# A change to a kernel

A Trainium2 kernel in raw Bass. Each change is traced through the code before it is run; then its result is given, and at the end why.

## The inputs

From the reference program:

~~~python
D_MODEL = 2048
BATCH = 1
SEQ = 512
DEPTH = 1
MEM_LEN = 256
EPS = 1e-6
HG_HEADS = 6
HG_DK = 128
HG_DV = 128
HG_WIDTH = HG_HEADS * HG_DK
HG_CHUNK = 64
DIL_GROUPS = ((128, 1), (512, 4), (2048, 16))
DIL_HEADS_PER_GROUP = 4
DIL_HEADS = DIL_HEADS_PER_GROUP * len(DIL_GROUPS)
DIL_HEAD_DIM = 64
DIL_WIDTH = DIL_HEADS * DIL_HEAD_DIM
DIL_QBLOCK = 128
ALIBI_MAX = 8.0
MEM_HEADS = 4
MEM_HEAD_DIM = 128
MEM_WIDTH = MEM_HEADS * MEM_HEAD_DIM
N_BRANCH = 3
MIX_WIDTH = HG_WIDTH + DIL_WIDTH + MEM_WIDTH
N_IN = 5 * HG_WIDTH + 3 * DIL_WIDTH + MEM_WIDTH + N_BRANCH * D_MODEL
PEER_HEADS = 8
PEER_NKEYS = 128
PEER_N_EXPERTS = PEER_NKEYS * PEER_NKEYS
PEER_HALF = 128
PEER_QDIM = 2 * PEER_HALF
PEER_TOPK = 16
PEER_TBLOCK = 64
kernel_name = "hybrid_hgrn2_dilated_mem_peer_encoder"
_drawn_inputs = setup_inputs
def setup_inputs(seed: int = 0) -> dict:
    key = jax.random.key(seed)
    ks = jax.random.split(key, 20)
    f32 = jnp.float32
    def nrm(k, shape, scale):
        return jax.random.normal(k, shape, f32) * scale
    D = D_MODEL
    return {
        "x": nrm(ks[0], (BATCH, SEQ, D), 1.0),
        "mem": nrm(ks[1], (BATCH, MEM_LEN, D), 1.0),
        "g_mix": 1.0 + nrm(ks[2], (DEPTH, D), 0.02),
        "w_in": nrm(ks[3], (DEPTH, D, N_IN), D ** -0.5),
        "b_gate": nrm(ks[4], (DEPTH, N_BRANCH * D), 0.02),
        "lb_fwd_logits": nrm(ks[5], (DEPTH + 1, HG_WIDTH), 0.1),
        "lb_bwd_logits": nrm(ks[6], (DEPTH + 1, HG_WIDTH), 0.1),
        "g_hgrn": 1.0 + nrm(ks[7], (DEPTH, HG_DV), 0.02),
        "w_mem_kv": nrm(ks[8], (DEPTH, D, 2 * MEM_WIDTH), D ** -0.5),
        "g_mem": 1.0 + nrm(ks[9], (DEPTH, D), 0.02),
        "w_up": nrm(ks[10], (DEPTH, MIX_WIDTH, D), MIX_WIDTH ** -0.5),
        "w_out": nrm(ks[11], (DEPTH, D, D), D ** -0.5),
        "g_ffn": 1.0 + nrm(ks[12], (DEPTH, D), 0.02),
        "w_peer_q": nrm(ks[13], (DEPTH, D, PEER_HEADS * PEER_QDIM), D ** -0.5),
        "peer_sub_keys": nrm(ks[14], (DEPTH, 2, PEER_NKEYS, PEER_HALF), PEER_HALF ** -0.5),
        "peer_u": nrm(ks[15], (DEPTH, PEER_N_EXPERTS, D), D ** -0.5),
        "peer_v": nrm(ks[16], (DEPTH, PEER_N_EXPERTS, D), 0.5),
        "g_final": 1.0 + nrm(ks[17], (D,), 0.02),
    }
def setup_inputs(seed=0):
    import zlib
    import numpy as np
    out = dict(_drawn_inputs(seed))
    spreads = {}
    factors = {'b_gate': 5.08, 'g_hgrn': 14.327, 'g_mem': 7.655, 'g_final': 7.988, 'g_ffn': 3.147}
    for name, (base, spread) in spreads.items():
        noise = np.random.default_rng([zlib.crc32(name.encode()), seed]).standard_normal(out[name].shape)
        drawn = base * np.exp(spread * noise) if base else spread * noise
        out[name] = __import__('jax').numpy.asarray(drawn.astype(out[name].dtype))
    for name, factor in factors.items():
        out[name] = (out[name] * factor).astype(out[name].dtype)
    return out
~~~

## The kernel

This version passes the check below. Parts that the changes do not touch are left out, as marked.

~~~python
from contextlib import ExitStack
import concourse.bass as bass
from concourse import mybir
ALU = mybir.AluOpType
ACT = mybir.ActivationFunctionType
F32 = mybir.dt.float32
F32R = mybir.dt.float32r
U32 = mybir.dt.uint32
I32 = mybir.dt.int32
AX_X = mybir.AxisListType.X
P = 128
D = 2048
KT = D // P
T = 512
TT = T // P
# ... lines 16 to 58 left out
PAIRS_FROM = U_1 + U_2 + 2
PAIRS = (NK - PAIRS_FROM) // 2
SEVEN = ["11", "s2", "12", "s3", "s1", "22", "s4"]
TH = T // 2
assert PAIRS % 4 == 0 and 2 * PAIRS_FROM % 4 == 0
assert N_MEM_GATES + DIL_S * N_DIL_GATES + HG * N_HG_GATES == N_GATE
DILATIONS = (1, 4, 16)
REACH = 64
C_ID, C_ONE, C_DM = 0, P, 2 * P
C_SCAN = C_DM + 3 * DMW
C_IOTA = C_SCAN + TT * (P + 1)
C_IO16 = C_IOTA + P
C_SL = C_IO16 + TOPK
NCONST = C_SL + 12
P_MIX, P_MEM, P_FFN, P_FIN = 0, KT, 2 * KT, 3 * KT
P_BG = 4 * KT
P_LBF = P_BG + N_GATE
P_LBB = P_LBF + 2 * HG
P_HG = P_LBB + 2 * HG
NPRM = P_HG + 1
class Steps:
    def __init__(self, sem, names, base=0):
        self.sem, self.names, self.n = sem, list(names), len(names)
        self.where = {s: k + 1 for k, s in enumerate(self.names)}
        self.base, self.next = base, 0
        assert len(self.where) == self.n
    def done(self, instruction, name):
        assert self.names[self.next % self.n] == name, (self.names[self.next % self.n], name)
        self.next += 1
        instruction.then_inc(self.sem, 1)
    def at(self, name, it=0):
        return it * self.n + (self.base + self.where[name])
    def wait(self, eng, name, it=0):
# ... lines 92 to 97 stand in the diff
    dve = ["rcp"]
    if r in (0, 2):
# ... lines 100 to 106 stand in the diff
    for k, (h, tt) in enumerate(u):
        pe += [f"pt{h}{tt}"] + ([f"pv{u[k - 1][0]}{u[k - 1][1]}"] if k else [])
        pe += [f"sc{u[k + 2][0]}{u[k + 2][1]}"] if k + 2 < len(u) else []
    pe += [f"pv{MH - 1}{TT - 1}"]
    dve = [f"vm{h}" for h in range(MH)]
    def steps(names, k):
        return [f"{s}{u[k][0]}{u[k][1]}" for s in names] if k < len(u) else []
    dve += steps(("mx", "nm"), 0) + steps(("mx", "nm"), 1) + steps(("rc", "sp"), 0)
    for k, (h, tt) in enumerate(u):
        dve += steps(("rc", "sp"), k + 1) + [f"ev{h}{tt}"] + ([f"ov{h - 1}"] if h and tt == 0 else [])
        dve += steps(("mx", "nm"), k + 2)
    return pe, dve + [f"ov{MH - 1}"], [f"ex{h}{tt}" for h, tt in u]
PREPARED_AT = [0, 2, 4, 6, 8, 10, 12, 13]
def gathers_at():
    at = {}
    for e in range(P):
        at.setdefault(1 + e if e < HID_BLOCK else 33 + (3 * (e - HID_BLOCK)) // 2, []).append(("act", e))
    for e in range(P):
        at.setdefault(36 + (3 * e) // 2, []).append(("row", e))
    return at
GATHERS = gathers_at()
def rows_added_at(q):
    return [e for what, e in GATHERS.get(q - ROW_LAG, []) if what == "row"]
T_READY = [8, 10, 12]
SCATTERS = [(tt, TOPK * h + k) for h in range(PH) for tt in range(TG) for k in range(TOPK)]
def key_tiles(g, tt):
    return (0, TT) if g == 0 else (tt, tt + 1)
TRIPLES = [(tt, a) for tt in range(TT) for a in range(2)]
def dil_names():
    n = len(TRIPLES)
    def maxima(q):
        return [f"{s}{q}{g}" for g in range(3) for s in ("sm", "mx")] + [f"{s}{q}" for s in ("nm", "mm", "dd")]
    def weights(q):
# ... lines 140 to 168 left out
def topk_names():
# ... lines 170 to 175 left out
    return dve + ["sub", "hi", "lo", "hif", "lof", "eq0", "pr0", "out0", "eq1", "pr1", "out1"]
def encoder_block_kernel(nc, x_t, mem_t, const, level_mask, params, sub_keys_t,
                         w_kv, w_in, w_up, w_out, w_pq, w_u, w_v, out_t):
    ctx = ExitStack()
    with ctx:
        def sb(name, shape, dt=F32):
            return ctx.enter_context(nc.sbuf_tensor(name, shape, dt))
        def sem(name):
            return ctx.enter_context(nc.semaphore(name))
# ... lines 185 to 203 left out
        prm = sb("parameters", [P, NPRM])
# ... lines 205 to 209 left out
        ident = cst[:, C_ID:C_ID + P]
# ... lines 211 to 215 left out
        psum = ctx.enter_context(nc.psum_tensor("banks", [P, 8, T], F32))
        bank = [psum[:, b] for b in range(8)]
# ... lines 218 to 250 left out
        gate_exp = sem("gate_exp")
        gate_soft = sem("gate_soft")
        zeros_made = sem("zeros_made")
        gates_zeroed = sem("gate_matrix_zeroed")
        gates_added = [sem(f"gates_added{t}") for t in range(TG)]
        gelu_out = [sem(f"gelu_out{b}") for b in range(2)]
        residual_in = [sem(f"residual_in{k}") for k in range(TT)]
        gates_read = [sem(f"gate_matrix_in{b}") for b in range(2)]
        gelu_in = [sem(f"gelu_in{b}") for b in range(4)]
        hid_product = sem("hid_product")
        hid_hi = sem("hid_hi")
        hid_lo = sem("hid_lo")
        y_added = sem("y_added")
        result_out = sem("result_out")
        v_moved = [sem(f"v_moved{b}") for b in range(4)]
        sparse_index = sem("sparse_index")
        act_in = [sem(f"act_in{b}") for b in range(P // HID_BLOCK)]
        rows_in = [sem(f"rows_in{b}") for b in range(ROW_BUFS)]
        rows_added = sem("rows_added")
        sparse_saved = sem("sparse_saved")
        sparse_turned = sem("sparse_turned")
        t_step = sem("quarter_sum_step")
        t_hi = sem("quarter_sum_hi")
        t_lo = sem("quarter_sum_lo")
        pair_sum = sem("pair_weight_sum")
        pair_hi = sem("pair_hi")
        pair_lo = sem("pair_lo")
        pair_done = sem("pair_product_done")
        pair_copied = sem("pair_first_product_copied")
        pair_out = sem("pair_result_step")
        pair_gelu = sem("pair_gelu")
        squared = [sem(f"squared{r}") for r in range(4)]
        summed = [sem(f"squares_summed{r}") for r in range(4)]
        norm_constants = sem("norm_constants")
# ... lines 285 to 290 stand in the diff
        hp, hd, ha = (Steps(sem(f"hg_{e}"), n, b) for e, n, b in zip(("pe", "dve", "act"), hg_names(), (0, 1, 0)))
        UP = ["bg", "m1", "m2", "m3", "a1", "a2"]
        up = Steps(sem("merge_dve"), UP, 2 * len(UP))
        tk = Steps(sem("topk_dve"), topk_names(), 1)
        def by_class(v):
            return v.rearrange("p (u s r) -> p r s u", r=4, s=4)
        def in_order(v):
            return v.rearrange("p (r s u) -> p r s u", r=4, s=4)
        def dil_scores(g):
            return bank[2] if g == 0 else bank[3][:, P * (g - 1):P * g]
        def dil_turned(g):
            return bank[4] if g == 0 else bank[7][:, P * (g - 1):P * g]
        def mix_tile(k):
            return early(k) if k < HT else hres if k == KT - 1 else late[:, k - HT]
        def square_slot(r, k, width):
            if k < KT - 1 and r < 2:
                return bank[2 + k % 4][:, 0:width]
            return nsq[:, k % 2, 0:width]
        def square_slots(r):
            return 4 if r < 2 else 2
        def norm_bank(r):
            return bank[7 - r % 2]
        def carve(at, *shape):
            n = 1
            for k in shape:
                n *= k
            assert at + n <= WA, (at, shape)
            v = arena[:, at:at + n]
            names = "abcd"[:len(shape)]
            if len(shape) > 1:
                v = v.rearrange(f"p ({' '.join(names)}) -> p {' '.join(names)}",
                                **{k: s for k, s in zip(names[:-1], shape[:-1])})
            return v
        class Area:
# ... lines 325 to 338 left out
        nrm = a(T)
# ... lines 340 to 414 left out
        for n in ("t2", "t1", "t4"):
            operand_t[n] = [nc.alloc_sbuf_tensor_at(f"{n}_{part}", [P, HT, TH], F32R,
                                                    offset=arena_at + 4 * (a.at + k * HT * TH))
                            for k, part in enumerate(("hi", "lo"))]
# ... lines 419 to 429 left out
        yv = a(KT, T)
# ... lines 431 to 442 left out
        rms = [small[:, 24 + TT * r:24 + TT * r + TT] for r in range(4)]
# ... lines 444 to 468 left out
        def _(sp):
# ... lines 470 to 509 left out
            def stream_values(w, first):
# ... lines 511 to 515 left out
                def residual(part):
                    four = slice(TT * part, TT * part + TT)
                    sp.dma_start(yv[:, four], res_dram[four].rearrange("k p t -> p k t")).then_inc(residual_in[part], 16)
# ... lines 519 to 558 left out
        def _(pool):
# ... lines 560 to 564 left out
            def odd_tiles(r, src, his, lows):
                for k in range(1, KT, 2):
                    norm[r][0].wait(pool, f"hi{k}")
                    odd_low[r].done(nc.gpsimd.tensor_tensor(lows[:, k], src[:, k], his[:, k], ALU.subtract), f"lo{k}")
# ... lines 569 to 577 left out
                    pool.wait_ge(sparse_index, N_INDEX)
                    pool.wait_ge(gates_zeroed, 16 * NK // HT)
                if e % TOPK == 0 and e:
                    pool.wait_ge(gates_added[tt], 16 * e)
                nc.gpsimd.indirect_dma_start(gate_values, bass.IndirectOffsetOnAxis(gate_index[:, tt, e:e + 1], 0),
                                             sel[:, 2, tt, e:e + 1], None, compute_op=ALU.add)\
                    .then_inc(gates_added[tt], 16)
            for tt, e in SCATTERS:
                add_gate(tt, e)
            low_halves(2 * C_V, 2 * C_V + 4)
            act_values = act_dram.rearrange("j i (t o) -> (j i t) o", o=1)
            def gather_act(e):
                if e == 0:
                    pool.wait_ge(sparse_index, N_INDEX)
                    for b in range(2):
                        pool.wait_ge(gelu_out[b], 16 * (NK // 2) + 16)
                nc.gpsimd.indirect_dma_start(act_sparse[:, e:e + 1], None, act_values,
                                             bass.IndirectOffsetOnAxis(act_index[:, e:e + 1], 0))\
                    .then_inc(act_in[e // HID_BLOCK], 16)
            def gather_row(e):
                if e == 0:
                    for b in range(4):
                        pool.wait_ge(v_moved[b], 16 * (2 * NK // 4))
                if e >= ROW_BUFS:
                    pool.wait_ge(rows_added, e - ROW_BUFS + 1)
                nc.gpsimd.indirect_dma_start(rows[:, e % ROW_BUFS], None, v_rows,
                                             bass.IndirectOffsetOnAxis(v_index[:, e:e + 1], 0))\
                    .then_inc(rows_in[e % ROW_BUFS], 16)
            for q in range(2 * NK):
                m = 2 * C_V + 4 + q
                if m < HALVES:
                    pool.wait_ge(w_hi_made, m + 1)
                    nc.gpsimd.tensor_tensor(wlo[m % 4][:], raw[m % 4][:], whi[m % 4][:], ALU.subtract)\
# ... lines 611 to 616 stand in the diff
            def round_half(q, s, first=False):
                act.wait_ge(w_loaded[s], 16 * q + 16)
                if not first:
                    act.wait_ge(half_done, 4 * q + (s - 3))
                A.activation(whi[s][:], raw[s][:], ACT.Copy).then_inc(w_hi_made, 1)
            def ahead(n, i, per, part):
                m = 2 * n + 4 + part
                round_half(i * (per // 2) + m // 4, m % 4)
            def chunk_ready(n, i, per):
                act.wait_ge(half_done, i * (2 * per) + (2 * n + 2))
            for b in range(2):
                act.dma_start(src_mem[:, HT * b:HT * b + HT], mem_t[:, HT * b:HT * b + HT]).then_inc(mem_in[b], 16)
            act.dma_start(cst[:, 0:C_DM], const[:, 0:C_DM]).then_inc(consts_in, 16)
            act.dma_start(prm[:], params).then_inc(consts_in, 16)
            for b in range(2):
                act.dma_start(src_x[:, HT * b:HT * b + HT], x_t[:, HT * b:HT * b + HT]).then_inc(x_in[b], 16)
            act.dma_start(cst[:, C_DM:NCONST], const[:, C_DM:NCONST]).then_inc(masks_in, 16)
            act.dma_start(lmask[:], level_mask).then_inc(masks_in, 16)
            act.sem_inc(acc_free, 2)
            act.sem_inc(acc2_free, 2)
            for s_ in (*gate_out, dil_out, hg_out, *gelu_out):
                act.sem_inc(s_, 16)
            for s_ in (gates_made, score_saved):
                act.sem_inc(s_, 1)
            act.sem_inc(pair_gelu, 3)
            act.sem_inc(pair_copied, 1)
            def square_tile(r, src, k, width):
                n = square_slots(r)
                if k >= n and not (r < 2 and k == KT - 1):
                    act.wait_ge(summed[r], k - n + 1)
                A.activation(square_slot(r, k, width), src[:, k], ACT.Square).then_inc(squared[r], 1)
            def norm_root(r, width):
                act.wait_ge(means, 2 * r + 1)
                if r == 0:
                    act.wait_ge(norm_constants, 2)
                norm[r][0].done(A.activation(rms[r][:, 0:width // P], norm_bank(r)[:, 0:width // P], ACT.Sqrt,
# ... lines 653 to 655 left out
            def norm_hi(r, src, k, out):
                norm[r][1].wait(act, f"xn{k}")
                norm[r][0].done(A.activation(out, src, ACT.Copy), f"hi{k}")
# ... lines 659 to 673 left out
            norm[0][1].wait(act, f"lo{KT - 2}")
            odd_low[0].wait(act, f"lo{KT - 1}")
            for c in range(N_KV):
# ... lines 677 to 680 left out
                A.activation(kvm[:, c], acc[c % 2][:, 0:MEM], ACT.Copy).then_inc(acc_free, 1)
# ... lines 682 to 690 left out
            norm[1][1].wait(act, f"lo{KT - 1}")
            with act.Fori(0, N_MQ // 2) as i:
                for u in range(2):
                    ahead(C_MQ + u, i, 2, 0)
                    chunk_ready(C_MQ + u, i, 2)
                    A.activation(qm[:, 2 * i + u], acc[u][:], ACT.Copy).then_inc(acc_free, 1)
                    ahead(C_MQ + u, i, 2, 1)
            def gate_chunk_out(n, i, per, b, waited):
                act.wait_ge(gate_out[b], waited + 16)
                A.activation(gst[:, b], acc[n % 2][:], ACT.Copy).then_inc(acc_free, 1)
# ... lines 701 to 703 left out
            for h in range(MH):
                for tt in range(TT):
                    u = (h * TT + tt) % 2
                    md.wait(act, f"nm{h}{tt}")
                    ma.done(A.activation(pm[:, u], bank[2 + u][:, 0:MEM], ACT.Exp, bias=mxs[:, 2 + u:3 + u],
                                         scale=float(P) ** -0.5, accum_out=mxs[:, 4 + u:5 + u]), f"ex{h}{tt}")
# ... lines 710 to 724 left out
            for i in range(DIL_S):
                first = C_D + i * N_D
                def exponentials(q):
# ... lines 728 to 730 left out
                    for g in range(3):
                        lo, hi = (P * v for v in key_tiles(g, TRIPLES[q][0]))
                        da.done(A.activation(pd[:, u, g, lo:hi], pd[:, u, g, lo:hi], ACT.Exp, bias=dnm[u][:, g:g + 1],
                                             accum_out=dsum[u][:, g:g + 1]), f"ex{q}{g}")
                for c in range(N_DIL):
# ... lines 736 to 742 left out
                    A.activation(in_order(qkv[:, c // 3, c % 3]), by_class(acc[n % 2]), ACT.Copy,
                                 scale=0.125 if c < 3 else 1.0).then_inc(acc_free, 1)
# ... lines 745 to 747 left out
                for q in range(len(TRIPLES)):
                    for g in range(1, 3):
                        dp.wait(act, f"pt{q}2", i)
                        da.done(A.activation(ptd[:, q % 2, TT - 1 + g], dil_turned(g), ACT.Copy), f"ev{q}{g}")
# ... lines 752 to 771 left out
            def hg_head(p, v, last=False):
# ... lines 773 to 775 left out
                for c in range(N_HGC - 1):
# ... lines 777 to 780 left out
                    if c == 0:
                        hd.wait_iterations(act, i)
                        A.activation(hq, a_[:], ACT.Copy).then_inc(acc_free, 1)
                    elif c == 1:
                        A.activation(hv, a_[:], ACT.Copy).then_inc(acc_free, 1)
# ... lines 786 to 792 left out
                for x in range(2 * N_HG_GATES + 2):
# ... lines 794 to 798 left out
                    if x == 1:
                        chunk_ready(n, p, per)
                        A.activation(hgt, acc[n % 2][:], ACT.Copy)
# ... lines 802 to 807 left out
                    if 0 <= l < 7:
# ... lines 809 to 814 left out
                        ha.done(A.activation(ee[:, :, 0:blk // 2], te[:, :, 0:blk // 2], ACT.Exp, scale=-1.0), f"ee{l}")
                        ha.done(A.activation(ee[:, :, blk // 2:blk], te[:, :, blk // 2:blk], ACT.Exp), f"eo{l}")
                    if x == 8:
                        hd.wait(act, "ts1", i)
                        ha.done(A.activation(hdec, hb[:, :, :, P], ACT.Exp), "dec")
                        for d in range(2):
# ... lines 821 to 824 left out
                            ha.done(A.activation(he[:, 1], ht[:, d], ACT.Exp, scale=-1.0), f"x2{d}")
# ... lines 826 to 848 left out
            def mix_high(k):
# ... lines 850 to 853 left out
                A.activation(xhi[:, k], mix_tile(k), ACT.Copy).then_inc(mix_hi, 1)
# ... lines 855 to 884 left out
            for k in range(KT):
# ... lines 886 to 888 left out
                A.activation(xhi[:, k], merged[:, k], ACT.Copy).then_inc(merged_hi, 1)
# ... lines 890 to 911 left out
            norm[2][1].wait(act, f"lo{KT - 2}")
            odd_low[2].wait(act, f"lo{KT - 1}")
            def save_scores(u, i):
                act.wait_ge(score_done, 2 * i + (u + 1))
                A.activation(scores[:, :, 2 * i + u], bank[2 + u][:].rearrange("p (a b) -> p a b", a=TT), ACT.Copy)\
                    .then_inc(score_saved, 1)
            def query_chunk(u, i):
                chunk_ready(C_PQ + u, i, 2)
                A.activation(qpt[:, u], acc[u][:], ACT.Copy).then_inc(acc2_free, 1)
# ... lines 921 to 957 left out
            def operand_hi(i, u, name):
# ... lines 959 to 967 left out
                A.activation(whi[operand_slot(u, name)][:], operand_source(name), ACT.Copy).then_inc(pair_hi, 1)
# ... lines 969 to 978 left out
            def quarter_sums_hi():
                for k, n in enumerate(("t1", "t2", "t4")):
                    act.wait_ge(t_step, T_READY[k])
                    A.activation(operand_t[n][0][:], summed_t[n][1], ACT.Copy).then_inc(t_hi, 1)
            def third_sum_hi():
                act.wait_ge(half_done, 2 * (C_U + PAIRS_FROM) - 1)
                for k in range(2):
                    A.activation(xhi[:, 4 * k:4 * k + 4, TH:T], t3_parts[k], ACT.Copy).then_inc(t_hi, 1)
# ... lines 987 to 994 left out
            def hidden(s, k, half):
                act.wait_ge(hid_product, 8 * s + (k + 1))
                A.activation(xhi[:, 8 * half + k, 0:TD], products(s)[:, k % 2], ACT.Copy).then_inc(hid_hi, 1)
# ... lines 998 to 1001 left out
            def value_hi(s):
                act.wait_ge(w_loaded[s], 16 * (2 * C_V // 4) + 16)
                act.wait_ge(pair_done, 7 * PAIRS - 3 + s)
                A.activation(whi[s][:], raw[s][:], ACT.Copy).then_inc(w_hi_made, 1)
            def pair(i, u, last=False):
# ... lines 1007 to 1015 left out
                A.activation(first_product, bank[4][:, 0:TH], ACT.Copy).then_inc(pair_copied, 1)
# ... lines 1017 to 1044 left out
                gelu(eg.rearrange("p a b -> p (a b)")[:, TH:3 * TH], eg.rearrange("p a b -> p (a b)")[:, TH:3 * TH])
                act.wait_ge(pair_gelu, 12 * i + (3 * (u + 1) + 3))
                for b in range(2):
                    act.dma_start(act_dram[8 * i + (PAIRS_FROM + 2 * u + b)].rearrange("p (h t) -> p h t", h=2), quads[:, b])                        .then_inc(gelu_out[b], 16)
            with act.Fori(0, PAIRS // 4 - 1) as i:
                for u in range(4):
                    pair(i, u)
            for k in range(4):
                load_gelu(0, k)
            for u in range(4):
                pair(PAIRS // 4 - 1, u, u == 3)
            for r in range(2):
                load_gates(1, r)
            for b in range(2):
                act.wait_ge(gelu_out[b], 16 * (NK // 2) + 16)
            def sub_block(s, par, prepare, more):
                for x in range(KT):
                    if prepare and x in PREPARED_AT:
                        k = PREPARED_AT.index(x)
                        hidden(s + 1, k, 1 - par)
                        if k < 4:
                            load_gelu(s + 1, k + 4)
                        elif more:
                            load_gelu(s + 2, k - 4)
                        if more and k % 4 == 3:
                            load_gates(s + 2, k // 4)
                    m = 2 * C_V + KT * par + x + 4
                    if isinstance(s, int) and s == 15:
                        if x == 0:
                            act.wait_ge(rows_added, P)
                            for c in range(4):
                                A.activation(saved[:, T * c:T * c + T], bank[4 + c], ACT.Copy).then_inc(sparse_saved, 1)
                        if x < KT - 4:
# ... lines 1078 to 1083 stand in the diff
                    else:
                        round_half((s - par) * 4 + m // 4, m % 4)
            with act.Fori(0, 7) as i:
                for par in range(2):
                    sub_block(2 * i + par, par, True, True)
            sub_block(14, 0, True, False)
# ... lines 1090 to 1097 stand in the diff
        def _(dve):
            V = nc.vector
            for s_ in (dd.sem, hd.sem, tk.sem):
                dve.sem_inc(s_, 1)
            dve.sem_inc(up.sem, 2 * len(UP))
            dve.sem_inc(out_read, 2)
            dve.sem_inc(pair_out, 4)
            dve.sem_inc(pair_sum, 4)
            dve.sem_inc(pair_lo, 7)
            V.memset(one_over_d, 1.0 / D).then_inc(norm_constants, 1)
            V.memset(epsilon, EPS).then_inc(norm_constants, 1)
            def sum_tile(r, k, width):
                dve.wait_ge(squared[r], k + 1)
                if k == 0:
                    V.tensor_copy(nrm[:, 0:width], square_slot(r, 0, width)).then_inc(summed[r], 1)
                else:
                    dve.wait_ge(summed[r], k)
                    V.tensor_tensor(nrm[:, 0:width], nrm[:, 0:width], square_slot(r, k, width), ALU.add)\
                        .then_inc(summed[r], 1)
            for k in range(KT - 1):
                sum_tile(0, k, MEM)
            dve.wait_ge(consts_in, 32)
            lgt = prm[:, P_LBF:P_LBF + 24].rearrange("p (d l h) -> p d l h", d=2, l=2)
            sh = lbs[:, 0:24].rearrange("p (d l h) -> p d l h", d=2, l=2)
            ex = lbs[:, 24:48].rearrange("p (d l h) -> p d l h", d=2, l=2)
            mx = lbs[:, 48:60].rearrange("p (d h) -> p d h", d=2)
            sm = lbs[:, 60:72].rearrange("p (d h) -> p d h", d=2)
            count = [0]
            def pause(steps, after, name, it):
                steps.wait(dve, after, it)
                steps.done(V.memset(small[:, 76:77], 0.0), name)
            def link(ins):
                count[0] += 1
                ins.then_inc(lb_dve, 1)
                dve.wait_ge(lb_dve, count[0])
            link(V.tensor_tensor(mx[:, 0], lgt[:, 0, 0], lgt[:, 0, 1], ALU.max))
            link(V.tensor_tensor(mx[:, 1], lgt[:, 1, 0], lgt[:, 1, 1], ALU.max))
            for d in range(2):
                for l in range(2):
                    link(V.tensor_tensor(sh[:, d, l], lgt[:, d, l], mx[:, d], ALU.subtract))
            def norm_rest(r, src, width, gcol, his=None, lows=None):
                na_, nd_ = norm[r]
                b = norm_bank(r)[:, 0:width]
                n = width // P
                na_.wait(dve, "sqrt")
                nd_.done(V.reciprocal(rms[r][:, 0:n], rms[r][:, 0:n]), "rcp")
                dve.wait_ge(means, 2 * r + 2)
# ... lines 1145 to 1151 stand in the diff
                        lo(k - 1)
                if r == 1:
                    dve.wait_ge(half_done, 2 * N_KV)
                    for k in range(KT):
                        lo(k)
            dve.wait_ge(mem_in[0], 16)
            dve.wait_ge(mem_in[1], 16)
            norm_rest(0, src_mem, MEM, P_MEM, mhi, mlo)
            dve.wait_ge(lb_act, 1)
            for d in range(2):
                link(V.tensor_tensor(sm[:, d], ex[:, d, 0], ex[:, d, 1], ALU.add))
            link(V.reciprocal(sm, sm))
            for d in range(2):
                link(V.tensor_tensor(lbt[:, :, 2 * d], ex[:, d, 0], sm[:, d], ALU.mult))
            for d in range(2):
                link(V.tensor_scalar(lbt[:, :, 2 * d + 1], lbt[:, :, 2 * d], -1.0, 1.0, ALU.mult, ALU.add))
            for k in range(KT - 1):
                sum_tile(1, k, T)
            dve.wait_ge(x_in[0], 16)
            dve.wait_ge(x_in[1], 16)
            norm_rest(1, src_x, T, P_MIX, xhi, xlo)
            V.memset(early_b[:], 0.0).then_inc(zeros_made, 1)
            for h in range(MH):
                mp.wait(dve, f"vt{h}")
                md.done(V.tensor_copy(vm[:, :, h, :], bank[4 + h % 2][:, 0:MEM].rearrange("p (a b) -> p a b", a=MT)),
                        f"vm{h}")
            def save_output(h):
                if h >= 2:
                    dve.wait_ge(mem_out[h % 2], 16)
                mp.wait(dve, f"pv{h}{TT - 1}")
                md.done(V.tensor_copy(om[:, h % 2], bank[6 + h % 2][:]), f"ov{h}")
            units = [(h, tt) for h in range(MH) for tt in range(TT)]
            def mem_maximum(k):
# ... lines 1185 to 1227 left out
            table_step(V.tensor_tensor(apart, place, ident, ALU.mult))
# ... lines 1229 to 1242 left out
            for i in range(DIL_S):
# ... lines 1244 to 1251 left out
                def maxima(q):
                    tt, a_ = TRIPLES[q]
                    u = q % 2
                    for g in range(3):
                        lo, hi = (P * v for v in key_tiles(g, tt))
                        dp.wait(dve, f"sc{q}{2 if g else 0}", i)
                        dd.done(V.scalar_tensor_tensor(pd[:, u, g, lo:hi],
                                                       dist[:, g, 3 * P - P * tt + lo:3 * P - P * tt + hi],
# ... lines 1260 to 1262 left out
                        dd.done(V.reduce_max(dmx[u][:, g:g + 1], pd[:, u, g, lo:hi], AX_X), f"mx{q}{g}")
# ... lines 1264 to 1268 left out
                def weights(q):
# ... lines 1270 to 1279 left out
                    for g in range(3):
                        lo, hi = (P * v for v in key_tiles(g, TRIPLES[q][0]))
                        dd.done(V.tensor_scalar(pd[:, u, g, lo:hi], pd[:, u, g, lo:hi], dw[:, g:g + 1], None,
# ... lines 1283 to 1312 left out
            def hg_head(pair, v, last=False):
# ... lines 1314 to 1333 left out
                def level_diff(l):
                    L = LEVELS[l]
                    for d in range(2):
# ... lines 1337 to 1341 left out
                        hd.done(V.tensor_tensor(o, b, ref.unsqueeze(3).broadcast_to([P, TT, P // (2 * L), 2 * L]),
# ... lines 1343 to 1346 left out
                def keep_level(l):
                    hp.wait(dve, f"pl{l}", i)
                    pause(hd, f"cp{l - 1}" if l else "a0", f"wait{l}", i)
                    hd.done(V.copy_predicated(ham, lmask[:, l:l + 1, :].broadcast_to([P, TT, P]),
# ... lines 1351 to 1367 left out
                for d in range(2):
                    ha.wait(dve, "eo6", i)
                    hd.done(V.tensor_tensor(ht[:, d].rearrange("p (a b) -> p a b", a=TT),
                                            hb[:, d, :, 1 - d:P + 1 - d],
                                            hb[:, d, :, P:P + 1].broadcast_to([P, TT, P]), ALU.subtract), f"ts{d}")
# ... lines 1373 to 1411 left out
                hd.done(V.scalar_tensor_tensor(hres, bank[6][:], prm[:, P_HG:P_HG + 1], hr, ALU.mult, ALU.mult), "o1")
# ... lines 1413 to 1425 left out
            bg_v = prm[:, P_BG:P_BG + N_GATE].rearrange("p (b j) -> p b j", b=3)
# ... lines 1427 to 1429 left out
            def merge_tile(u, i, last=False):
# ... lines 1431 to 1438 left out
                if last:
                    V.memset(nrm, 0.0).then_inc(summed[2], 1)
# ... lines 1441 to 1459 left out
            def residual_tile(u, i, last=False):
# ... lines 1461 to 1464 left out
                if not last:
                    dve.wait_ge(squared[2], 2 * i + (u + 1))
                    dve.wait_ge(summed[2], 2 * i + (u + 1))
                    V.tensor_tensor(nrm, nrm, square_slot(2, u, T), ALU.add).then_inc(summed[2], 1)
# ... lines 1469 to 1476 left out
            with dve.Fori(0, PH) as i:
# ... lines 1478 to 1497 left out
                tk.done(V.tensor_tensor(cand, v16[:, :, 0].unsqueeze(3).broadcast_to([P, TT, TOPK, TOPK]),
                                        v16[:, :, 1].unsqueeze(2).broadcast_to([P, TT, TOPK, TOPK]), ALU.add), "cand")
# ... lines 1500 to 1515 left out
                tk.done(V.tensor_tensor(sel[:, 2, :, bass.ds(TOPK * i, TOPK)], best,
                                        best[:, :, 0:1].broadcast_to([P, TT, TOPK]), ALU.subtract), "sub")
                tk.wait(dve, "Ib3", i)
                tk.done(V.tensor_scalar(phi, pos, 4, None, ALU.logical_shift_right), "hi")
                tk.done(V.tensor_scalar(plo, pos, 15, None, ALU.bitwise_and), "lo")
                tk.wait(dve, "lo", i)
                tk.done(V.tensor_copy(phif, phi), "hif")
                tk.done(V.tensor_copy(plof, plo), "lof")
                for p, f in ((0, phif), (1, plof)):
                    tk.wait(dve, "lof", i)
                    tk.done(V.tensor_tensor(
                        eq.rearrange("p a b c -> p (a b) c"), f.rearrange("p a b -> p (a b)").unsqueeze(2).broadcast_to([P, TT * TOPK, TOPK]),
                        iota16.unsqueeze(1).broadcast_to([P, TT * TOPK, TOPK]), ALU.is_equal), f"eq{p}")
                    tk.wait(dve, f"eq{p}", i)
                    tk.done(V.tensor_tensor(eq2, eq, i16f[:, :, p].unsqueeze(2).broadcast_to([P, TT, TOPK, TOPK]),
# ... lines 1531 to 1539 left out
            V.tensor_tensor(e, e, brcp.unsqueeze(2).broadcast_to([P, TT * PH, TOPK]), ALU.mult).then_inc(gate_soft, 1)
# ... lines 1541 to 1543 left out
            index_step(1, V.tensor_tensor(hid_sparse, ident, iota, ALU.mult))
# ... lines 1545 to 1624 left out
            def pair(i, u, last=False, between=lambda: None):
# ... lines 1626 to 1642 left out
                add(z6_c11, first_product.unsqueeze(1).broadcast_to([P, 2, TH]), both(5))
# ... lines 1644 to 1653 left out
                add(z75, z6_c11[:, 0:1].broadcast_to([P, 2, TH]), both(6))
# ... lines 1655 to 1703 left out
            for s in range(16):
                for x in range(KT):
# ... lines 1706 to 1713 left out
                    if s == 15 and x == 0:
                        dve.wait_ge(sparse_turned, 1)
                        for k in range(KT):
                            ins = V.tensor_tensor(yv[:, k, TD:T], yv[:, k, TD:T],
# ... lines 1718 to 1720 left out
                    V.tensor_tensor(yv[:, x, 0:TD], yv[:, x, 0:TD], bank[x % 4][:, 0:TD], ALU.add).then_inc(y_added, 1)
# ... lines 1722 to 1727 left out
            norm_rest(3, yv, T, P_FIN)
        @block.tensor
        def _(pe):
            M = nc.tensor
            def pe_loop(first, end):
                return nc.Fori(first, end, engines=bass.OrderedEngineSet([mybir.EngineType.PE]), hint_back_edge=True)
            def half(m, s, out, tiles, k0, first, last, his=xhi, los=xlo, ready=None, width=T):
                pe.wait_ge(w_lo_made, m + 1)
                for k in tiles:
# ... lines 1737 to 1740 left out
                    M.matmul(out, whi[s][:, k], h, start=f, stop=False)
                    M.matmul(out, whi[s][:, k], l, start=False, stop=False)
                    ins = M.matmul(out, wlo[s][:, k], h, start=False, stop=e)
# ... lines 1744 to 1757 left out
            def mean_of_squares(r, width, sums):
# ... lines 1759 to 1761 left out
                for tt in range(width // P):
                    for s, part in enumerate((nrm, last)):
                        ins = M.matmul(norm_bank(r)[:, tt:tt + 1], part[:, P * tt:P * tt + P], one_over_d,
                                       start=(s == 0), stop=(s == 1))
                ins.then_inc(means, 1)
            def spread(r, width):
                norm[r][1].wait(pe, "rcp")
                for tt in range(width // P):
                    ins = M.matmul(norm_bank(r)[:, P * tt:P * tt + P], rms[r][:, tt:tt + 1].broadcast_to([P, P]), ident,
                                   start=True, stop=True)
                ins.then_inc(means, 1)
# ... lines 1773 to 1775 left out
            def tiles_split(r):
                return lambda k: (odd_low[r] if r in odd_low and k % 2 else norm[r][1]).wait(pe, f"lo{k}")
# ... lines 1778 to 1798 left out
            for h in range(MH):
                if h >= 2:
                    md.wait(pe, f"vm{h - 2}")
                for m in range(MT):
                    ins = M.transpose(bank[4 + h % 2][:, P * m:P * m + P], kvm[:, MH + h, P * m:P * m + P], ident)
                mp.done(ins, f"vt{h}")
            units = [(h, tt) for h in range(MH) for tt in range(TT)]
            def mem_scores(k):
# ... lines 1807 to 1809 left out
                mp.done(M.matmul(bank[2 + k % 2][:, 0:MEM], qm[:, h, P * tt:P * tt + P], kvm[:, h],
                                 start=True, stop=True), f"sc{h}{tt}")
            def mem_output(k):
# ... lines 1813 to 1816 left out
                for m in range(MT):
                    ins = M.matmul(bank[6 + h % 2][:, P * tt:P * tt + P], vm[:, m, h], ptm[:, k % 2, m],
# ... lines 1819 to 1822 left out
            for k, (h, tt) in enumerate(units):
# ... lines 1824 to 1832 left out
                for m in range(MT):
                    ins = M.transpose(bank[4 + u][:, P * m:P * m + P], pm[:, u, P * m:P * m + P], ident)
# ... lines 1835 to 1840 left out
            for i in range(DIL_S):
                first = C_D + i * N_D
                def scores_of(q):
                    tt, a_ = TRIPLES[q]
                    r = slice(64 * a_, 64 * a_ + 64)
                    for g in range(3):
                        lo, hi = (P * v for v in key_tiles(g, tt))
                        if q:
                            dd.wait(pe, f"sm{q - 1}{2 if g else 0}", i)
                        dp.done(M.matmul(dil_scores(g), qkv[r, 0, g, P * tt:P * tt + P], qkv[r, 1, g, lo:hi],
                                         start=True, stop=True), f"sc{q}{g}")
                def values_turned(g):
# ... lines 1853 to 1855 left out
                    for st in range(TT):
                        ins = M.transpose(bank[5 + g % 2][:, P * st:P * st + P], qkv[:, 2, g, P * st:P * st + P], ident)
# ... lines 1858 to 1872 left out
                for q, (tt, a_) in enumerate(TRIPLES):
# ... lines 1874 to 1878 left out
                    for g in range(3):
# ... lines 1880 to 1882 left out
                        lo, hi = key_tiles(g, tt)
                        for st in range(lo, hi):
                            ins = M.transpose(dil_turned(g)[:, P * (st - lo):P * (st - lo) + P],
                                              pd[:, q % 2, g, P * st:P * st + P], ident)
# ... lines 1887 to 1893 left out
                    if a_:
                        if tt >= 2:
                            dd.wait(pe, f"od{tt - 2}", i)
                        for g in range(3):
                            lo, hi = key_tiles(g, tt)
                            for b in range(2):
                                (da if g else dd).wait(pe, f"ev{q - 1 + b}{g}", i)
                                for st in range(lo, hi):
                                    ins = M.matmul(bank[5 + tt % 2][:, P * g:P * g + P], vp[:, g, b, st],
                                                   ptd[:, b, st if g == 0 else TT - 1 + g],
                                                   start=(b == 0 and st == lo), stop=(b == 1 and st == hi - 1))
                            dp.done(ins, f"pv{tt}{g}")
            dd.wait_iterations(pe, DIL_S)
            def hg_head(p, v):
# ... lines 1908 to 1914 left out
                def per_tile(out, lhs, rhs, name):
                    for tt in range(TT):
                        ins = M.matmul(out[:, P * tt:P * tt + P], lhs[:, P * tt:P * tt + P],
                                       rhs[:, P * tt:P * tt + P], start=True, stop=True)
                    hp.done(ins, name)
                for x in range(2 * N_HG_GATES + 2):
# ... lines 1921 to 1924 left out
                    if x == 0:
                        hd.wait_iterations(pe, i)
                        for tt in range(TT):
                            ins = M.transpose(bank[2][:, P * tt:P * tt + P], hv[:, P * tt:P * tt + P], ident)
# ... lines 1929 to 1938 left out
                    if x == 10:
                        for d in range(2):
                            hd.wait(pe, f"ks{d}", i)
                            for k in range(3):
                                t0 = P * (k + d)
                                ins = M.transpose(bank[4 + d][:, P * k:P * k + P], hkst[:, d, t0:t0 + P], ident)
                            hp.done(ins, f"kt{d}")
                    if x == 11:
                        for d in range(2):
                            hd.wait(pe, f"et{d}", i)
                            for k in range(3):
                                ins = M.matmul(bank[6 + d][:, P * k:P * k + P], hkn[:, d, k], hvn[:, k + d],
                                               start=True, stop=True)
                            hp.done(ins, f"u{d}")
                    if x == 12:
                        hd.wait(pe, "sb0", i)
                        for tt in range(TT):
                            o = bank[6][:, P * tt:P * tt + P]
                            cols = slice(P * tt, P * tt + P)
                            if tt:
                                M.matmul(o, hst[:, 0, tt - 1], hqs[:, 0, cols], start=True, stop=False)
                            if tt < TT - 1:
                                M.matmul(o, hst[:, 1, tt], hqs[:, 1, cols], start=(tt == 0), stop=False)
                            ins = M.matmul(o, hvn[:, tt], ham[:, tt], start=False, stop=True)
                        hp.done(ins, "o")
                    if x == 13:
                        ha.wait(pe, "sq", i)
                        hp.done(M.matmul(bank[7][:], ones, hosq, start=True, stop=True), "nm")
# ... lines 1967 to 1997 left out
            def scores_of(u, i):
# ... lines 1999 to 2001 left out
                for tt in range(TT):
                    ins = M.matmul(bank[2 + u][:, P * tt:P * tt + P], qpt[:, u, P * tt:P * tt + P], skt[:, u],
# ... lines 2004 to 2031 left out
            def product_of(i, u, name, out, k0, b0, his=xhi, los=xlo):
# ... lines 2033 to 2035 left out
                for k in range(HT):
                    h, l = his[:, k0 + k, cols], los[:, k0 + k, cols]
                    M.matmul(out, whi[s][:, k], h, start=k == 0, stop=False)
                    M.matmul(out, whi[s][:, k], l, start=False, stop=False)
                    ins = M.matmul(out, wlo[s][:, k], h, start=False, stop=k == HT - 1)
# ... lines 2041 to 2052 left out
                product_of(i, u, "s3", bank[6][:, 0:TH], 0, TH)
                product_of(i, u, "s1", bank[6][:, TH:T], 0, 0, *operand_t["t1"])
                result(4)
                product_of(i, u, "22", bank[7][:, 0:TH], 0, 0, *operand_t["t4"])
                product_of(i, u, "s4", bank[7][:, TH:T], HT, TH)
            with pe_loop(0, PAIRS // 4 - 1) as i:
                for u in range(4):
                    pair(i, u)
            for u in range(4):
                pair(PAIRS // 4 - 1, u)
            pe.sem_inc(half_done, 4 * PAIRS)
            pe.wait_ge(acc2_free, 2 * PH + PAIRS_FROM + 2)
            def sub_block_products(s, par):
                first = isinstance(s, int) and s == 0
                for x in range(KT):
                    if not (first and x < 4):
                        pe.wait_ge(y_added, KT * s + (x - 3))
                    if not first and x == 0:
                        pe.wait_ge(hid_lo, 8 * s + 8)
                    if isinstance(s, int) and s == 15 and x == 2:
                        pe.wait_ge(sparse_saved, 4)
                        for k in range(KT):
                            ins = M.transpose(y_sparse[:, P * k:P * k + P], saved[:, P * k:P * k + P], ident)
                        ins.then_inc(sparse_turned, 1)
                    m = KT * s + (2 * C_V + x)
                    half(m, (2 * C_V + x) % 4, bank[x % 4][:, 0:TD], list(range(8)), 8 * par, True, True, width=TD,
                         ready=(lambda k: pe.wait_ge(hid_lo, k + 1)) if first and x == 0 else None)\
                        .then_inc(half_done, 1)
            sub_block_products(0, 0)
            sub_block_products(1, 1)
            with pe_loop(1, 7) as i:
                for par in range(2):
                    sub_block_products(2 * i + par, par)
            sub_block_products(14, 0)
            sub_block_products(15, 1)
            mean_of_squares(3, T, KT - 1)
            spread(3, T)
def _constants():
    import numpy as np
    c = np.zeros((P, NCONST), np.float32)
    c[:, C_ID:C_ID + P] = np.eye(P)
    c[:, C_ONE:C_ONE + P] = 1
    gap = np.arange(DMW)[None, :] - 3 * P - np.arange(P)[:, None]
    for g, dil in enumerate(DILATIONS):
        ok = (gap % dil == 0) & (np.abs(gap) <= REACH * dil)
        c[:, C_DM + g * DMW:C_DM + (g + 1) * DMW] = np.where(ok, np.abs(gap), 1e32)
    s = np.ones((TT, P + 1))
    s[:, 0] = 0
    c[:, C_SCAN:C_SCAN + TT * (P + 1)] = s.reshape(-1)
    c[:, C_IOTA:C_IOTA + P] = np.arange(P)
    c[:, C_IO16:C_IO16 + TOPK] = np.arange(TOPK)
    heads = np.arange(12).reshape(3, 2, 2).transpose(1, 0, 2).reshape(-1)
    c[:, C_SL:C_SL + 12] = -np.exp2(-8.0 * (heads + 1) / 12)
    k = np.arange(P)
    m = np.zeros((P, 7, P), np.int32)
    for l, L in enumerate(LEVELS):
        blk, odd = k // (2 * L), (k // L) % 2
        m[:, l] = (blk[:, None] == blk[None, :]) & (odd[:, None] != odd[None, :])
    return c, m
def kernel(**inputs):
    import numpy as np
    import concourse.bacc as bacc
    from concourse import mybir as _mybir
    from concourse.bass_utils import run_bass_kernel_spmd
    a = {k: np.asarray(v) for k, v in inputs.items()}
    def cols(v):
        return v.reshape(-1, P).T
    def rows(v):
        return np.ascontiguousarray(v.T.reshape(KT, P, -1).transpose(1, 0, 2))
    def halves(w):
        n = w.shape[1] // P
        return np.ascontiguousarray(w.reshape(2, HT, P, n, P).transpose(3, 0, 2, 1, 4)).reshape(2 * n, P, HT, P)
    w_in = a["w_in"][0]
# ... lines 2126 to 2141 left out
    prm = np.concatenate([cols(a["g_mix"][0]), cols(a["g_mem"][0]), cols(a["g_ffn"][0]), cols(a["g_final"]),
# ... lines 2143 to 2145 left out
    arrays = {
        "x_t": rows(a["x"][0]), "mem_t": rows(a["mem"][0]), "const": const, "level_mask": mask,
        "params": np.ascontiguousarray(prm),
# ... lines 2149 to 2162 left out
~~~

## The check

Each version is built for the chip and then run in the instruction-level simulator with its race detector on. The run must end, and the outputs must be finite and agree with the reference within bounds. A version can fail by a data race, a semaphore race, a deadlock, NaN or inf, wrong values, a read of memory that it has not written, or a refusal by the build. The simulator fills memory that was never written with NaN and refuses most reads of bytes that still belong to an earlier tile.

## Change 1, to the kernel above

~~~diff
--- before.py
+++ after.py
@@ -92,6 +92,7 @@
         eng.wait_ge(self.sem, self.at(name, it))
     def wait_iterations(self, eng, it):
         eng.wait_ge(self.sem, it * self.n + self.base)
+POOL_TILES = 4
 def norm_names(r):
     act = ["sqrt"] + [f"hi{k}" for k in range(KT)]
     xn, lo = [f"xn{k}" for k in range(KT)], [f"lo{k}" for k in range(KT)]
@@ -100,7 +101,9 @@
         for k in range(0, KT, 2):
             dve += [xn[k], xn[k + 1], lo[k]]
         return act, dve
-    return act, dve + xn + (lo if r == 1 else [])
+    if r == 3:
+        return act[:1], dve + xn[POOL_TILES:]
+    return act, dve + xn + lo
 def mem_names():
     u = [(h, tt) for h in range(MH) for tt in range(TT)]
     pe = [f"vt{h}" for h in range(MH)] + [f"sc{h}{tt}" for h, tt in u[:2]]
@@ -285,6 +288,8 @@
         means = sem("means_of_squares")
         norm = [tuple(Steps(sem(f"norm_{e}{r}"), n) for e, n in zip(("act", "dve"), norm_names(r)))
                 for r in range(4)]
+        root_copied = sem("last_norm_copied")
+        last_scaled = sem("last_norm_pool_tiles")
         odd_low = {r: Steps(sem(f"norm_pool{r}"), [f"lo{k}" for k in range(1, KT, 2)]) for r in (0, 2)}
         mp, md, ma = (Steps(sem(f"mem_{e}"), n) for e, n in zip(("pe", "dve", "act"), mem_names()))
         dp, dd, da = (Steps(sem(f"dil_{e}"), n, b) for e, n, b in zip(("pe", "dve", "act"), dil_names(), (0, 1, 0)))
@@ -611,6 +616,9 @@
                         .then_inc(w_lo_made, 1)
                 for what, e in GATHERS.get(q, []):
                     (gather_act if what == "act" else gather_row)(e)
+            pool.wait_ge(root_copied, 1)
+            for k in range(POOL_TILES):
+                nc.gpsimd.tensor_tensor(yv[:, k], yv[:, k], nrm, ALU.mult).then_inc(last_scaled, 1)
         @block.scalar
         def _(act):
             A = nc.scalar
@@ -1078,6 +1086,8 @@
                             round_half((2 * C_V + KT * s + x + 4) // 4, (x + 4) % 4)
                         act.wait_ge(y_added, KT * s + x + 1)
                         square_tile(3, yv, x, T)
+                        if x < POOL_TILES:
+                            A.activation(yv[:, x], yv[:, x], ACT.Copy, scale=prm[:, P_FIN + x:P_FIN + x + 1])
                     elif isinstance(s, int):
                         m = 2 * C_V + KT * s + x + 4
                         round_half(m // 4, m % 4)
@@ -1090,8 +1100,13 @@
             sqrt_table()
             sub_block(15, 1, False, False)
             norm_root(3, T)
-            for k in range(0, KT, 2):
-                norm[3][1].wait(act, f"xn{k + 1}")
+            act.wait_ge(means, 8)
+            A.activation(nrm, norm_bank(3)[:, 0:T], ACT.Copy).then_inc(root_copied, 1)
+            for k in (4, 6, 0, 8, 10, 2, 12, 14):
+                if k < POOL_TILES:
+                    act.wait_ge(last_scaled, k + 2)
+                else:
+                    norm[3][1].wait(act, f"xn{k + 1}")
                 act.dma_start(out_t[k:k + 2].rearrange("k p t -> p k t"), yv[:, k:k + 2]).then_inc(result_out, 16)
             act.wait_ge(result_out, 16 * (KT // 2))
         @block.vector
@@ -1145,7 +1160,7 @@
                 def lo(k):
                     na_.wait(dve, f"hi{k}")
                     nd_.done(V.tensor_tensor(lows[:, k], src[:, k], his[:, k], ALU.subtract), f"lo{k}")
-                for k in range(KT):
+                for k in range(POOL_TILES if r == 3 else 0, KT):
                     nd_.done(V.scalar_tensor_tensor(src[:, k], src[:, k], prm[:, gcol + k:gcol + k + 1],
                                                     b, ALU.mult, ALU.mult), f"xn{k}")
                     if r in odd_low and k % 2:
~~~

### Trace

1. The diff, hunk by hunk.
   - `POOL_TILES = 4` at module level, after `Steps`.
   - `norm_names(3)`: the ACT list becomes `act[:1]`; the DVE list becomes `rcp` plus `xn4`..`xn15`.
   - Two new semaphores, `root_copied` and `last_scaled`.
   - Pool tail: a wait on `root_copied`, then four in-place multiplies of `yv[:, k]` by `nrm`.
   - ACT, sub-block 15: an in-place scale of `yv[:, 0..3]` by `prm[:, P_FIN + x]`.
   - ACT tail: a copy of `norm_bank(3)` into `nrm`, then output DMAs in the order 4, 6, 0, 8, 10, 2, 12, 14.
   - `norm_rest`: for r = 3 the scaling loop starts at 4.

2. Names and step counts. The early return for r in (0, 2) is untouched. For r = 1 the last return is still `xn + lo`. For r = 3, `rcp` is 1, `xn4` is 2, `xn5` is 3 and `xn15` is 13. `done` asserts the order; the loop `range(4, 16)` calls `xn4` first after `rcp`, as listed. On ACT, `sqrt` stays at 1 and no `hi` is made for r = 3. The call `norm_rest(3, yv, T, P_FIN)` passes no `his`, and `if r in odd_low` excludes 3, so no removed name is used. Closed.

3. Could tiles 0..3 be scaled before they are final? ACT runs `act.wait_ge(y_added, KT * s + x + 1)`: 241 for x = 0, 244 for x = 3. DVE adds into `yv[:, x, 0:TD]` with `.then_inc(y_added, 1)`. The sparse addition to `yv[:, k, TD:T]` for every k stands under `s == 15 and x == 0`, ahead of that increment. So when 241 is met, both halves of tile 0 are in. Later DVE adds at s = 15 touch tile x only. No printed later write touches tiles 0..3 before the norm. Closed.

4. Does the scale spoil the mean of squares? `square_tile(3, yv, x, T)` reads `yv[:, x]` into `nsq[:, x % 2]` first, and the scale follows on ACT. The Trainium skill's page on PSUM calls the ScalarE queue strict FIFO, and both instructions stream the same addresses in the same order. The square's reads therefore likely stay ahead of the scale's writes, though no wait or drain orders the two. The sum takes its values from `nsq`, so the gain does not enter it. The scale's own output is its input range, element for element.

5. Are the scale operands written? `prm` is its own tensor, loaded early under `consts_in`. DVE waits `consts_in` for 32 long before it can raise `y_added`, and ACT waits on `y_added`; the load is ordered through that chain. Columns 48..51 are the `g_final` columns that DVE used for k = 0..3. A Copy with a scale already occurs (`scale=0.125 if c < 3 else 1.0`), and the ScalarE page allows the scale to be a per-partition pointer. The operand is legal.

6. Who else uses `nrm`? It is the running sum: `sum_tile` writes it, and `mean_of_squares(3, T, KT - 1)` has PE read it as the stationary operand. That function raises `means` to 7. ACT then takes the root, DVE the reciprocal (`rcp`), and PE's `spread` raises `means` to 8. ACT's copy waits `means` at 8, so the PE reads of `nrm` and the DVE sums are past. `norm_rest` reads the bank, not `nrm`. Nothing still needs the old contents.

7. Is the bank complete at the copy? `spread` writes four 128-column matmuls, and the increment is on the last one. The PSUM and TensorE pages say matmuls complete in program order, so all 512 columns of bank 6 are present. Earlier uses also give `means` two increments per r, so 8 is the total after r = 3. No earlier set can meet it.

8. Does the copy meet another access to bank 6? `norm_bank(3)` is `bank[7 - 1]`, bank 6. DVE waits `means` at 8 as well, then reads the same columns through `b` in twelve instructions. ACT's copy is not ordered against them. Both are reads; neither engine writes the bank, and PE has no printed write after `spread`. As a byte race there is none, as no write is involved. The Trainium skill's PSUM page does say that two engines on one bank and quadrant collide on the chip, reads against reads included. The check runs in the simulator, and its stated race is two unordered accesses, a bank conflict among them. Whether that counts two reads is not settled by the printed lines. This remains the open risk.

9. Pool's inputs. Pool waits `root_copied` at 1, raised by the ACT copy. That copy follows the four scales on the same ACT queue, so the increment covers them and `nrm`. The operands are SBUF only; Pool's lack of PSUM access is the reason for the copy. The four multiplies touch different tiles. DVE writes tiles 4..15, disjoint from Pool's 0..3. Pool's earlier gathers write `rows` and `act_sparse`, not `yv`.

10. Output DMAs. For k = 0 the wait is `last_scaled` at 2 (tiles 0, 1); for k = 2 it is 4 (tiles 2, 3). Pool's increments 1..4 come in tile order from one engine. The Pool page warns that cores run apart, but completion needs all eight cores, so each increment marks a finished tile. For the others, `xn5`, `xn7`, ..., `xn15` are waited for, and 4, 6, 8, 10, 12, 14 all exist. The eight DMAs cover all pairs, and the final wait of 16 * 8 still matches.

11. Could anything wait in a ring? Pool waits on ACT's copy; ACT waits on PE's `spread`, PE on DVE's `rcp`, DVE on ACT's `sqrt`. None of these waits on Pool's tail. ACT's k = 0 DMA waits on Pool, whose need is already issued before it. Pool's earlier gathers are complete before ACT reads `saved`, since `rows_added` at P is awaited there. The extra ACT scales only delay what follows them on ACT. No cycle.

12. Values. For k < 4 the result is (y·g)·b, for k ≥ 4 the DVE's (y·g)·b. The order of products is the same, in fp32.

13. Forecast. The riskiest new write is ACT's copy over `nrm`, closed by `act.wait_ge(means, 8)`. The one open point is the unordered ACT and DVE reads of bank 6, which would show as a bank conflict if the detector counts two reads. All counts agree, and a pass is the likelier outcome.

Verdict before the run: it passes the check (chance of passing: 60 in 100).

### Result

The version failed with a data race.

~~~text
PsumBankConflict: PSUM bank conflict (core 0): Activation READ(banks) and the earlier DVE READ(banks) both use PSUM bank 6, partitions 0-31, and nothing orders them: the earlier instruction is DVE instruction #3370 and engine Activation is only synchronized with DVE instructions through #3358.
Prior Instruction I-12334 : DVE TensorScalarPtr out=[dt.float32@arena_set+8704:[[15400, 128], [1, 512]]] in=[dt.float32@arena_set+8704:[[15400, 128], [1, 512]], dt.float32@parameters_set+63:[[137, 128], [1, 1]], dt.float32@banks_set+3072:[[4096, 128], [1, 512]]] op0=AluOpType.mult reverse0=False op1=AluOpType.mult reverse1=False apply_transpose=False is_tensor_scalar_addr=False is_scalar_tensor_tensor=True is_tensor_tensor_scan=False negate_second_output=False  update:S[norm_dve3]++1
Current Instruction I-7569 : ACT Activation wait:S[means_of_squares]>=8 out=[dt.float32@arena_set+14336:[[15400, 128], [1, 512]]] in=[dt.float32@banks_set+3072:[[4096, 128], [1, 512]], 0, 1, 0] func=ActivationFunctionType.Copy  update:S[last_norm_copied]++1
~~~

## Trying a fix

Step 8 found this. The pair is ACT's `nrm` copy and DVE #3370, `xn15` (column 63 is `P_FIN + 15`), both on bank 6; #3358 matches `rcp`, twelve earlier. DVE must wait for `root_copied` before reading; the reverse order would hold Pool behind all twelve multiplies.

~~~diff
--- before.py
+++ after.py
@@ -1158,4 +1158,6 @@
                 nd_.done(V.reciprocal(rms[r][:, 0:n], rms[r][:, 0:n]), "rcp")
                 dve.wait_ge(means, 2 * r + 2)
+                if r == 3:
+                    dve.wait_ge(root_copied, 1)
                 def lo(k):
                     na_.wait(dve, f"hi{k}")
~~~

With the wait, ACT's copy completes before `xn4` starts, so all twelve DVE reads of bank 6 follow it. The new edge closes no ring: the copy needs `means` at 8, which needs only `rcp`, issued before the wait. `root_copied` rises once, so two waiters at 1 are safe. No step count or buffer changes. The remaining risk is a fault hidden behind the first, in the in-place scales or Pool's tail; the ordering of Pool's tail traces clean. Chance of passing: 91 in 100.

The patched version passed the check.

The run confirms that the added wait clears the bank 6 conflict and uncovers no second fault in the simulator; it shows nothing of a chip, where the patched version was not run. The patch cures the fault: ACT's copy now precedes all twelve DVE reads. It gives up the overlap of that copy with DVE's multiplies and keeps the rest of the change.

## Why change 1 failed

The rule that decides the case is in the Trainium skill's PSUM page: two engines on one bank and quadrant must be ordered, reads against reads included.

In this last norm, before the change, ACT read bank 6 only for the root, and DVE waited for `sqrt`; after `spread` DVE was its sole reader.

By that page, overlapping ScalarE and VectorE reads raise `PSUM_COLLISION` and mostly return wrong data, so the harm on a chip is real.

The trace in hindsight. Step 8 found the exact pair and stated that nothing orders it, then said that whether the check counts two reads "is not settled by the printed lines". The check as printed names a data race and no bank conflict, so that step's words "a bank conflict among them" are not in it; but the PSUM page, cited in that same step, counts a ScalarE read with a VectorE read as a collision. Step 13 again called this the open point and still forecast a pass.

Step 9 rests on the order of the ACT queue and step 10 on that of Pool; the counts in step 10 hold: `last_scaled` at 2 and 4, and eight DMAs of 16. Step 4 leans on strict FIFO for a write after a read on ACT; the patched version keeps those lines and passed, which settles nothing about a chip. The counts in steps 2 and 7 are right. Step 11 says that ACT reads `saved`; the printed line writes `saved` from banks 4 to 7, which leaves that step's conclusion as it was.

To carry over. When a change adds an access to a PSUM bank, treat it and any access by a different engine to the same bank and quadrant as a conflict unless something orders the two; this holds for two reads as well.
